# A change to a kernel

A Trainium2 kernel in Tile. Each change is traced through the code before it is run; then its result is given, and at the end why.

## The inputs

From the reference program:

~~~python
D_MODEL = 1024
BATCH = 1
SEQ = 512
DEPTH = 2
GRID_W = 64
CTX_LEN = 256
MLA_HEADS = 4
MLA_Q_RANK = 256
MLA_KV_RANK = 128
MLA_NOPE = 128
MLA_ROPE = 64
MLA_V = 128
MLA_SCALE = (MLA_NOPE + MLA_ROPE) ** -0.5
Q_BLOCK = 128
ROPE_BASE = 10000.0
ML_HEADS = 4
ML_DH = 64
ML_W = ML_HEADS * ML_DH
ML_CHUNK = 128
LRU_W = 256
LRU_BLOCKS = 4
LRU_BD = LRU_W // LRU_BLOCKS
CONV_W = 4
CONV_LEFT = 2
LRU_C = 8.0
D_FF = 4 * D_MODEL
EPS = 1e-6
MLA_IN = MLA_Q_RANK + MLA_KV_RANK + MLA_ROPE
ML_IN = 4 * ML_W + 4 * ML_HEADS
LRU_IN = 2 * LRU_W
D_IN = MLA_IN + ML_IN + LRU_IN
MIX_W = MLA_HEADS * MLA_V + ML_W + LRU_W
kernel_name = "hymba_style_mla_mlstm_rglru_diffusion_trunk"
_drawn_inputs = setup_inputs
def setup_inputs(seed: int = 0) -> dict:
    key = jax.random.key(seed)
    ks = jax.random.split(key, 24)
    L = DEPTH
    nrm = lambda k, shape, s: jax.random.normal(k, shape, jnp.float32) * s
    gk = jax.random.split(ks[11], 4)
    f_bias = jnp.linspace(3.0, 6.0, ML_HEADS, dtype=jnp.float32)
    ml_gate_bias = jnp.concatenate([
        nrm(gk[0], (L, ML_HEADS), 0.1),
        f_bias + nrm(gk[1], (L, ML_HEADS), 0.1),
        nrm(gk[2], (L, ML_HEADS), 0.1),
        f_bias + nrm(gk[3], (L, ML_HEADS), 0.1)], axis=-1)
    a0 = jax.random.uniform(ks[18], (L, 2, LRU_W), jnp.float32, minval=0.9, maxval=0.999)
    return {
        "x": nrm(ks[0], (BATCH, SEQ, D_MODEL), 1.0),
        "c": nrm(ks[1], (BATCH, D_MODEL), 1.0),
        "ctx": nrm(ks[2], (BATCH, CTX_LEN, D_MODEL), 1.0),
        "c_ctx": nrm(ks[3], (D_MODEL,), 1.0),
        "w_mod": nrm(ks[4], (L, D_MODEL, 6 * D_MODEL), 0.5 * D_MODEL ** -0.5),
        "b_mod": nrm(ks[5], (L, 6 * D_MODEL), 0.02),
        "w_in": nrm(ks[6], (L, D_MODEL, D_IN), D_MODEL ** -0.5),
        "mla_g_q": 1.0 + nrm(ks[7], (L, MLA_Q_RANK), 0.1),
        "mla_w_uq": nrm(ks[8], (L, MLA_Q_RANK, MLA_HEADS * (MLA_NOPE + MLA_ROPE)), MLA_Q_RANK ** -0.5),
        "mla_g_kv": 1.0 + nrm(ks[9], (L, MLA_KV_RANK), 0.1),
        "mla_w_ukv": nrm(ks[10], (L, MLA_KV_RANK, MLA_HEADS * (MLA_NOPE + MLA_V)), MLA_KV_RANK ** -0.5),
        "ml_gate_bias": ml_gate_bias,
        "lru_conv_w": nrm(ks[12], (L, CONV_W, LRU_W), CONV_W ** -0.5),
        "lru_conv_b": nrm(ks[13], (L, LRU_W), 0.02),
        "lru_w_a": nrm(ks[14], (L, 2, LRU_BLOCKS, LRU_BD, LRU_BD), LRU_BD ** -0.5),
        "lru_b_a": nrm(ks[15], (L, 2, LRU_W), 0.02),
        "lru_w_x": nrm(ks[16], (L, 2, LRU_BLOCKS, LRU_BD, LRU_BD), LRU_BD ** -0.5),
        "lru_b_x": nrm(ks[17], (L, 2, LRU_W), 0.02),
        "lru_lam": jnp.log(a0) - jnp.log1p(-a0),
        "w_out": nrm(ks[19], (L, MIX_W, D_MODEL), MIX_W ** -0.5),
        "w_ff1": nrm(ks[20], (L, D_MODEL, D_FF), D_MODEL ** -0.5),
        "w_ff2": nrm(ks[21], (L, D_FF, D_MODEL), D_FF ** -0.5),
        "final_g": 1.0 + nrm(ks[22], (D_MODEL,), 0.1),
    }
def setup_inputs(seed=0):
    import zlib
    import numpy as np
    out = dict(_drawn_inputs(seed))
    spreads = {}
    factors = {'mla_g_q': 8.0, 'mla_g_kv': 6.301, 'lru_conv_b': 4.437, 'lru_b_a': 31.519, 'lru_b_x': 8.0}
    for name, (base, spread) in spreads.items():
        noise = np.random.default_rng([zlib.crc32(name.encode()), seed]).standard_normal(out[name].shape)
        drawn = base * np.exp(spread * noise) if base else spread * noise
        out[name] = __import__('jax').numpy.asarray(drawn.astype(out[name].dtype))
    for name, factor in factors.items():
        out[name] = (out[name] * factor).astype(out[name].dtype)
    return out
~~~

## The kernel

This version passes the check below. Parts that the changes do not touch are left out, as marked.

~~~python
from contextlib import ExitStack
import numpy as np
import concourse.bass as bass
import concourse.tile as tile
from concourse import mybir
from concourse._compat import with_exitstack
F32 = mybir.dt.float32
F32R = mybir.dt.float32r
I32 = mybir.dt.int32
AF = mybir.ActivationFunctionType
OP = mybir.AluOpType
AX = mybir.AxisListType
PSUM = bass.MemoryType.PSUM
L = 2
D = 1024
NK = 8
SEQ = 512
CTX = 256
T = CTX + SEQ
NB = T // 128
NF = 32
FB = 4
NMR = 5
EPS = 1e-6
H = 4
NOPE = 128
ROPE = 64
VD = 128
QR = 256
KVR = 128
SCALE = (NOPE + ROPE) ** -0.5
DH = 64
GRID_W = 64
NEG = -1e30
COL_CONVW, COL_CONVB, COL_BA, COL_BX, COL_LAM = 0, 8, 10, 14, 18
COL_GQ, COL_GKV, COL_GB, COL_BMOD = 22, 24, 25, 26
NCOL_L = 74
COL_FG = L * NCOL_L
COL_C = COL_FG + 8
NCOLS = COL_C + 16
CST_ID, CST_COS, CST_SIN, CST_MASK = 0, 128, 128 + SEQ, 128 + 2 * SEQ
NCST = 1408
BOTH = [(0, CTX), (CTX, T)]
LAT = [(CTX, T)]
HALVES = [(CTX, CTX + SEQ // 2), (CTX + SEQ // 2, T)]
PO = 1024 - T
@with_exitstack
def trunk_kernel(ctx, tc, ins, out, dbg=None):
    nc = tc.nc
    dma = nc.sync.dma_start
    act = nc.scalar.activation
    V = nc.vector
    mm = nc.tensor.matmul
    const = ctx.enter_context(tc.tile_pool(name="const", bufs=1))
    wp = ctx.enter_context(tc.tile_pool(name="wp", bufs=3))
    sl = ctx.enter_context(tc.tile_pool(name="sl", bufs=1))
    sp = ctx.enter_context(tc.tile_pool(name="sp", bufs=2))
    pp = ctx.enter_context(tc.tile_pool(name="pp", bufs=1, space=PSUM))
    dp = ctx.enter_context(tc.tile_pool(name="dp", bufs=1, space=bass.MemoryType.DRAM))
    gdma = nc.gpsimd.dma_start
    SLOTS = {"u": 16, "z": 16, "lx": 4, "ls": 4, "aw": 3}
    SB = 3120
    def slot(tag, name, dt=F32, shape=None):
        return view(sl.tile([128, SB // 4], dt, tag=tag, bufs=SLOTS[tag], name=name), shape)
    def view(t, shape):
        if shape is None:
            return t[:, :T]
        n = int(np.prod(shape))
        names = "abcd"[:len(shape)]
        return t[:, :n].rearrange(f"p ({' '.join(names)}) -> p {' '.join(names)}",
                                  **{c: v for c, v in zip(names[1:], shape[1:])})
    def ps2(name="p2"):
        return pp.tile([128, 1024], F32, tag="p2", bufs=3, name=name)
    def ps1(name="p1"):
        return pp.tile([128, 512], F32, tag="p1", bufs=2, name=name)
    def dump(key, ap):
        if dbg is not None and key in dbg:
            dma(dbg[key], ap)
    ident = const.tile([128, 128], F32, name="ident")
    dma(ident, ins["cst"][:, CST_ID:CST_ID + 128])
    cols = const.tile([128, NCOLS], F32, name="cols")
    dma(cols, ins["cols"])
    x = [const.tile([128, T], F32, name=f"x{k}") for k in range(NK)]
    cst = const.tile([128, NCST - 128], F32, name="cst")
    cosT, sinT = cst[:, 0:SEQ], cst[:, SEQ:2 * SEQ]
    mask = cst[:, 2 * SEQ:2 * SEQ + 256].rearrange("p (d t) -> p d t", d=2)
    ones = const.tile([128, 1], F32, name="ones")
    nc.any.memset(ones, 1.0)
    nhalf = const.tile([128, 24], F32, name="nhalf")
    nc.any.memset(nhalf, -0.5)
    fold = const.tile([128, 2], F32, name="fold")
    V.reduce_sum(fold, ident.rearrange("p (j r) -> p r j", j=4)[:, 0:2], axis=AX.X)
    def col(l, c):
        return cols[:, l * NCOL_L + c:l * NCOL_L + c + 1]
    def run(g):
        for _ in g:
            pass
    def chain(*gens):
        for g in gens:
            yield from g
    def until(cond):
        while not cond():
            yield 0.3
    def slow(g, f):
        for c in g:
            yield f * c
    def weave(*gens):
        at = [[0.0, i, g] for i, g in enumerate(gens)]
        while any(e[2] is not filler for e in at):
            e = min(at)
            c = next(e[2], None)
            if c is None:
                at.remove(e)
            else:
                e[0] += c
                yield c
    def split_raw(src, shape):
        raw = wp.tile(shape, F32, tag="raw", bufs=3, name="raw")
        dma(raw, src)
        hi = wp.tile(shape, F32R, tag="whi", name="whi")
        lo = wp.tile(shape, F32R, tag="wlo", name="wlo")
        nc.scalar.copy(hi, raw)
        V.tensor_tensor(lo, raw, hi.bitcast(F32), op=OP.subtract)
        return hi, lo
    def split_act(src, a, b, tag, name, shape=None, tag2=None):
        hi = slot(tag, name + "h", F32R, shape)
        lo = slot(tag2 or tag, name + "l", F32R, shape)
        h, w = (hi[:, a:b], lo[:, a:b]) if shape is None else (hi, lo)
        nc.scalar.copy(h, src)
        V.tensor_tensor(w, src, h.bitcast(F32), op=OP.subtract)
        return hi, lo
    PASSES = ((0, 0), (0, 1), (1, 0))
    def mm3(dst, w, r, first, last):
        for i, (a, b) in enumerate(PASSES):
            mm(dst, w[a], r[b], start=first and i == 0, stop=last and i == 2)
    def dense(ps, wk, rk, segs, M=128):
        n = len(wk)
        for k in range(n):
            for i, (a, b) in enumerate(PASSES):
                for t0, t1 in segs:
                    mm(ps[:M, PO + t0:PO + t1], wk[k][a], rk[k][b][:, t0:t1],
                       start=(k == 0 and i == 0), stop=(k == n - 1 and i == 2))
            yield 1e-3 * (segs[-1][1] - segs[0][0]) * 1.3
    def rsqrt(v, n):
        y = sp.tile([128, 24], F32, tag="rsq", bufs=2, name="rsq")[:, :n]
        nc.gpsimd.tensor_tensor(y, v, nhalf[:, :n], op=OP.pow)
        return y
    class Norm:
        def __init__(self, segs, n, name):
            self.segs, self.n, self.name = segs, n, name
            self.acc = None
        def add(self, c, segs=None):
            a, e = (segs or self.segs)[0][0], (segs or self.segs)[-1][1]
            if self.acc is None:
                self.acc, self.has = slot("z", self.name + "acc"), set()
            if a not in self.has:
                self.has.add(a)
                act(self.acc[:, a:e], c[:, a:e], AF.Square)
            else:
                sq = slot("aw", self.name + "sq")
                act(sq[:, a:e], c[:, a:e], AF.Square)
                V.tensor_tensor(self.acc[:, a:e], self.acc[:, a:e], sq[:, a:e], op=OP.add)
        def columns(self, seg, out=None):
            a, e = seg
            nb = (e - a) // 128
            ps = ps1("nps")
            for i in range(nb):
                mm(ps[:, i:i + 1], self.acc[:, a + 128 * i:a + 128 * i + 128], ones, start=True, stop=True)
            v = sp.tile([128, 24], F32, tag="rsv", bufs=2, name="rsv")
            V.tensor_scalar(v[:, :nb], ps[:, :nb], 1.0 / self.n, EPS, op0=OP.mult, op1=OP.add)
            return ps, rsqrt(v[:, :nb], nb)
        def rinv(self, seg):
            ps, y = self.columns(seg)
            for i in range((seg[1] - seg[0]) // 128):
                mm(ps[:, 128 * i:128 * i + 128], y[:, i:i + 1].to_broadcast([128, 128]), ident, start=True, stop=True)
            return ps[:, :seg[1] - seg[0]]
    cs = const.tile([128, NK, 32], F32, name="cs")
    nc.any.memset(cs, 0.0)
    act(cs[:, :, 0:2], cols[:, COL_C:COL_C + 16].rearrange("p (k r) -> p k r", r=2), AF.Silu)
    modv = [const.tile([128, 6, NK, 2], F32, name=f"mod{l}") for l in range(L)]
    def mod_vec(l, v, pace):
        ps = ps1("modp")
        for k in range(NK):
            w = wp.tile([128, D], F32, tag="raw", bufs=3, name="modw")
            dma(w, ins["w_mod"][k * 128:(k + 1) * 128, v * D:(v + 1) * D])
            for j in range(4):
                mm(ps[32 * j:32 * j + 32, :256], cs[:, k, :], w[:, 256 * j:256 * j + 256],
                   start=(k == 0), stop=(k == NK - 1))
            if k < NK - 1:
                yield pace
        st = sp.tile([128, 256], F32, tag="vw", bufs=2, name="modst")
        V.tensor_copy(st, ps[:, :256])
        pt = ps1("modt")
        for hh in range(2):
            nc.tensor.transpose(pt[:, 128 * hh:128 * hh + 128], st[:, 128 * hh:128 * hh + 128], ident)
        b0 = l * NCOL_L + COL_BMOD + v * NK
        for hh in range(2):
            o = modv[l][:, v].rearrange("p (j e) r -> p e j r", e=2)[:, hh]
            i0 = pt[:, 128 * hh:128 * hh + 128].rearrange("p (j r) -> p j r", j=4)[:, :, 0:2]
            i1 = cols[:, b0:b0 + NK].rearrange("p (j e) -> p e j", e=2)[:, hh].unsqueeze(2).to_broadcast([128, 4, 2])
            V.tensor_tensor(o, i0, i1, op=OP.add)
        if v in (1, 4):
            V.tensor_scalar(modv[l][:, v], modv[l][:, v], 1.0, None, op0=OP.add)
        yield pace
    def mod_rows():
        cb = [[slot("z", "cb", shape=[512]) for _ in range(2)] for _ in range(2)]
        for r in range(2):
            ps = ps2("cbp")
            for k in range(NK):
                mm(ps[:, 128 * k:128 * k + 128], cs[:, k, r:r + 1].to_broadcast([128, 128]), ident, start=True, stop=True)
            for i in range(2):
                nc.scalar.copy(cb[r][i], ps[:, 512 * i:512 * i + 512])
        return cb, slot("z", "modjunk", shape=[512])
    def mod_dot(l, v, pace, rows):
        cb, junk = rows
        acc = sp.tile([128, NK, 2, 2], F32, tag="modacc", bufs=1, name="modacc")
        for m in range(NK):
            w = wp.tile([128, D], F32, tag="raw", bufs=3, name="modw")
            dma(w, ins["w_modT"][6 * l + v - NMR, m])
            for r in range(2):
                for i in range(2):
                    V.scalar_tensor_tensor(junk, w[:, 512 * i:512 * i + 512], 1.0, cb[r][i], op0=OP.mult, op1=OP.mult,
                                           accum_out=acc[:, m, i, r:r + 1])
            yield pace
        o = modv[l][:, v]
        V.tensor_tensor(o, acc[:, :, 0], acc[:, :, 1], op=OP.add)
        b0 = l * NCOL_L + COL_BMOD + v * NK
        V.tensor_tensor(o, o, cols[:, b0:b0 + NK].unsqueeze(2).to_broadcast([128, NK, 2]), op=OP.add)
        if v in (1, 4):
            V.tensor_scalar(o, o, 1.0, None, op0=OP.add)
        yield pace
    def mod_load(l, v, j, tags):
        ws = []
        for i, tag in enumerate(tags):
            w = slot(tag, "modw", shape=[2, 256])
            dma(w, ins["w_mod"][256 * i:256 * i + 256, v * D + 256 * j:v * D + 256 * j + 256]
                .rearrange("(k p) c -> p k c", p=128))
            ws.append(w)
        return ws
    def mod_block(l, v, j, ws):
        ps = ps1("modp")
        for k in range(NK):
            mm(ps[32 * (k % 4):32 * (k % 4) + 32, :256], cs[:, k, :], ws[k // 2][:, k % 2], start=(k < 4), stop=(k >= 4))
        st = sp.tile([128, 256], F32, tag="vw", bufs=2, name="modst")
        V.tensor_copy(st, ps[:, :256])
        pt = ps1("modt")
        b0 = l * NCOL_L + COL_BMOD + v * NK + 2 * j
        for hh in range(2):
            mm(pt[:, 2 * hh:2 * hh + 2], st[:, 128 * hh:128 * hh + 128], fold, start=True, stop=True)
        V.tensor_tensor(modv[l][:, v, 2 * j:2 * j + 2], pt[:, 0:4].rearrange("p (h r) -> p h r", r=2),
                        cols[:, b0:b0 + 2].unsqueeze(2).to_broadcast([128, 2, 2]), op=OP.add)
        if v in (1, 4):
            V.tensor_scalar(modv[l][:, v, 2 * j:2 * j + 2], modv[l][:, v, 2 * j:2 * j + 2], 1.0, None, op0=OP.add)
    def cond(seg):
        return 1 if seg[0] == 0 else 0
    def new_u():
        return [(slot("u", "uh", F32R), slot("u", "ul", F32R)) for _ in range(NK)]
    def modulated(l, v, segs, norm):
        u = new_u()
        for s in segs:
            modulate(l, v, s, norm.rinv(s), range(NK), u)
        return u
    def modulate(l, v, s, rinv, chunks, u):
        r, Q = cond(s), slice(*s)
        for k in chunks:
            xn = slot("aw", "xn")
            scale, shift = [modv[l][:, v + i, k, r:r + 1] for i in (1, 0)]
            V.scalar_tensor_tensor(xn[:, Q], x[k][:, Q], scale, rinv, op0=OP.mult, op1=OP.mult)
            hi, lo = u[k]
            act(hi[:, Q], xn[:, Q], AF.Identity, bias=shift)
            V.scalar_tensor_tensor(lo[:, Q], xn[:, Q], shift, hi[:, Q].bitcast(F32), op0=OP.add, op1=OP.subtract)
    def gated_add(l, v, m, ps, segs):
        for s in segs:
            r = cond(s)
            V.scalar_tensor_tensor(x[m][:, s[0]:s[1]], ps[:, PO + s[0]:PO + s[1]],
                                   modv[l][:, v, m, r:r + 1], x[m][:, s[0]:s[1]],
                                   op0=OP.mult, op1=OP.add)
    def wchunks(hl):
        return [(hl[0][:, k], hl[1][:, k]) for k in range(NK)]
    def out_proj(l, part, y, sweeps, norm=None):
        for segs in sweeps:
            for mp in range(NK // 2):
                w = split_raw(ins["w_outc"][l, part, mp], [128, 2, 4, 128])
                for mi in range(2):
                    m = 2 * mp + mi
                    ps = ps2("outp")
                    yield from dense(ps, [(w[0][:, mi, i], w[1][:, mi, i]) for i in range(4)], y, segs)
                    gated_add(l, 2, m, ps, segs)
                    if norm is not None:
                        norm.add(x[m], segs)
    class First:
        def __init__(self, wks, rk, Ms):
            self.wks, self.rk, self.Ms = wks, rk, Ms
            self.ps = [ps2("first") for _ in wks]
        def step(self, s, k):
            for ps, wk, M in zip(self.ps, self.wks, self.Ms):
                for i, (a, b) in enumerate(PASSES):
                    mm(ps[:M, PO + s[0]:PO + s[1]], wk[k][a][:, :M], self.rk[k][b][:, s[0]:s[1]],
                       start=(k == 0 and i == 0), stop=(k == NK - 1 and i == 2))
    def in_chunk(l, u, c, segs, got, M=128):
        w = wchunks(split_raw(ins["w_inc"][l, c], [128, NK, 128]))
        ps = ps2("inp")
        yield from dense(ps, [(a[:, :M], b[:, :M]) for a, b in w], u, segs, M)
        got(ps)
    def in_gates(l, u, z):
        z["kg"] = slot("z", "kg")
        z["spare"] = [slot("lx", "xp", shape=[SB // 4]) for _ in range(2)]
        z["xb"] = [t[:, :T + 6] for t in z["spare"]]
        for xp in z["xb"]:
            nc.any.memset(xp[:, 0:2], 0.0)
            nc.any.memset(xp[:, CTX + 2:CTX + 5], 0.0)
            nc.any.memset(xp[:, T + 5:T + 6], 0.0)
        w = [wchunks(split_raw(ins["w_inc"][l, c], [128, NK, 128])) for c in range(3)]
        first = First(w, u, [80, 128, 128])
        yield first
        act(z["kg"][:80], first.ps[0][:80, PO:], AF.Identity, bias=col(l, COL_GB)[:80])
        for xp, ps in zip(z["xb"], first.ps[1:]):
            nc.scalar.copy(xp[:, 2:2 + CTX], ps[:, PO:PO + CTX])
            nc.scalar.copy(xp[:, CTX + 5:T + 5], ps[:, PO + CTX:])
    def in_kvq(l, u, z, t0):
        z["kt"] = [slot("z", "kt", shape=[NB, 128]) for _ in range(2)]
        z["vt"] = [slot("z", "vt", shape=[NB, 2, DH + 1]) for _ in range(2)]
        for t in z["vt"]:
            nc.any.memset(t[:, :, :, DH:DH + 1], 1.0)
        for half in range(2):
            ws = [split_raw(ins["w_inkv"][l, half, i], [128, 4, 256]) for i in range(2)]
            for b in range(NB):
                ps = ps2("kvp")
                for k in range(NK):
                    w = ws[k // 4]
# ... lines 331 to 335 left out
                for p in range(2):
                    pv = ps[:, 128 * p:128 * p + 128]
                    if half == 0:
                        nc.scalar.copy(z["kt"][p][:, b], pv)
                    else:
                        nc.scalar.copy(z["vt"][p][:, b, :, 0:DH], pv.rearrange("p (h d) -> p h d", h=2))
        z["q"] = [slot("z", "mlq") for _ in range(2)]
        for c in range(2):
            yield from in_chunk(l, u, 3 + c, BOTH if t0 == 0 else LAT,
                                lambda ps: act(z["q"][c][:, t0:], ps[:, PO + t0:], AF.Copy, scale=DH ** -0.5))
    def in_mla(l, u, z, t0):
        lat = BOTH if t0 == 0 else LAT
        z["ckv"] = slot("z", "ckv")
        def got_kv(ps):
            nc.scalar.copy(z["ckv"], ps[:, PO:])
            norm = Norm(BOTH, KVR, "ckvn")
            norm.add(z["ckv"])
            for s in BOTH:
                V.scalar_tensor_tensor(z["ckv"][:, s[0]:s[1]], z["ckv"][:, s[0]:s[1]], col(l, COL_GKV), norm.rinv(s),
                                       op0=OP.mult, op1=OP.mult)
# ... lines 356 to 358 left out
        for c in range(2):
            def got(ps):
                norm.add(ps[:, PO:])
                g = col(l, COL_GQ + c)
                hi, lo = slot("z", "cqh", F32R), slot("z", "cql", F32R)
                act(hi[:, t0:], ps[:, PO + t0:], AF.Copy, scale=g)
                V.scalar_tensor_tensor(lo[:, t0:], ps[:, PO + t0:], g, hi[:, t0:].bitcast(F32),
                                       op0=OP.mult, op1=OP.subtract)
                z["cq"].append((hi, lo))
            yield from in_chunk(l, u, 10 + c, lat, got)
        qs = sp.tile([128, 2, NB], F32, tag="qsc", bufs=1, name="qsc")
# ... lines 370 to 376 left out
    def in_outgates(l, u, z, t0):
# ... lines 378 to 380 left out
        for c in range(2):
            yield from in_chunk(l, u, 7 + c, lat,
                                lambda ps: act(z["o"][c][:, t0:], ps[:, PO + t0:], AF.Tanh, scale=0.5))
        for c in range(2):
            def got(ps):
                g = slot("aw", "gelu")
                act(g[:, t0:], ps[:, PO + t0:], AF.Gelu_apprx_tanh)
                V.tensor_tensor(z["gb"][c][:, t0:], z["gb"][c][:, t0:], g[:, t0:], op=OP.mult)
                dump(f"yC{c}.{l}", z["gb"][c])
            yield from in_chunk(l, u, 5 + c, lat, got)
    def lru(l, z, t0):
        wl = wp.tile([128, 2, 2, 2, 128], F32, tag="raw", bufs=3, name="lruw")
        dma(wl, ins["w_lru"][l])
        lam = cols[:, l * NCOL_L + COL_LAM:l * NCOL_L + COL_LAM + 4]
        t = sp.tile([128, 6, 4], F32, tag="lrus", bufs=1, name="lrus")
        V.tensor_scalar(t[:, 0], lam, -1.0, None, op0=OP.mult)
        V.tensor_tensor(t[:, 1], t[:, 0], lam, op=OP.max)
        act(t[:, 1], t[:, 1], AF.Exp, scale=-1.0)
        V.tensor_scalar(t[:, 2], t[:, 1], 2.0, None, op0=OP.add)
        V.reciprocal(t[:, 2], t[:, 2])
# ... lines 401 to 410 left out
        hb = sp.tile([128, 8], F32, tag="lrub", bufs=1, name="lrub")
# ... lines 412 to 414 left out
        for c in range(2):
            xp = z["xb"][c]
            xst = slot("lx", "xs", shape=[SB // 4])
            z["spare"].append(xst)
            xs = xst[:, :T]
            w = [col(l, COL_CONVW + 4 * c + j) for j in range(4)]
# ... lines 421 to 428 left out
            for d in range(2):
                for g in range(2):
                    ps = ps2("lrup")
                    for a, b in BOTH:
                        mm(ps[:, PO + a:PO + b], wl[:, g, d, c], xs[:, a:b], start=True, stop=True)
# ... lines 434 to 473 left out
    R = 36
    MY = (1.2, 1.2, 1.0, 1.0)
    def ml_gates(l, z):
        kg = z["kg"]
        def row(tag, name, init=False):
            t = slot(tag, name)[:R]
            if init:
                nc.any.memset(t, 0.0)
            return t
# ... lines 483 to 491 left out
        V.scalar_tensor_tensor(lf, fg, 0.0, lf, op0=OP.min, op1=OP.subtract)
# ... lines 493 to 514 left out
        V.tensor_tensor(r, bb, m, op=OP.subtract)
# ... lines 516 to 526 left out
        P = slice(0, 4)
        V.tensor_copy(w2[P, 0:128], r[P, 0:128])
        V.tensor_tensor(c3(w2[P, 128:]), c3(r[P, 128:]), bc(m[P, 127:T - 1:128], NB - 1), op=OP.add)
        P = slice(32, 36)
# ... lines 531 to 546 left out
        wold = sp.tile([128, 2, 2, NB], F32, tag="wold", bufs=1, name="wold")
# ... lines 548 to 557 left out
        rd = dp.tile([2, 4, T], F32, name=f"r{l}")
# ... lines 559 to 562 left out
    def mlstm(l, z, t0):
        b0 = t0 // 128
        r, colt, wold = z["r"], z["colt"], z["wold"]
        def ccol(i, off, d, h, b):
            c = off + 32 * d + h
            return colt[i][:, b, c:c + 1]
# ... lines 569 to 578 left out
        C = [view(t, [2, NB, DH + 1]) for t in z["spare"][4:6]]
        for i in range(NB - 1):
            for d in range(2):
                b, nb = order[d][i], order[d][i + 1]
                vw = sp.tile([128, H, DH + 1], F32, tag="vw", bufs=2, name="vw")
# ... lines 584 to 604 left out
        B = slice(b0, NB)
# ... lines 606 to 609 left out
        def weights(h, d, w):
            w["w"] = wT = slot("aw", "wT")
            gdma(wT[:, t0:], r[d, h:h + 1, t0:].to_broadcast([128, T - t0]))
            for b in range(b0, NB):
                V.scalar_tensor_tensor(wT[:, 128 * b:128 * b + 128], wT[:, 128 * b:128 * b + 128], ccol(0, 0, d, h, b),
                                       mask[:, d], op0=OP.add, op1=OP.add)
            act(wT[:, t0:], wT[:, t0:], AF.Exp)
        def scores(h):
            p, hp = h // 2, slice(64 * (h % 2), 64 * (h % 2) + 64)
            sT[h] = ps2("sT")
            for b in range(b0, NB):
                bs = slice(128 * b, 128 * b + 128)
                mm(sT[h][:, PO + 128 * b:PO + 128 * b + 128], kT[p][hp, bs], z["q"][p][hp, bs], start=True, stop=True)
        def products(h, d, w):
            p, j = h // 2, h % 2
            hp, wT = slice(64 * j, 64 * j + 64), w["w"]
            w["pi"], w["pn"] = ps1("pi"), ps1("pn")
            for b in range(b0, NB):
                if b != order[d][0]:
                    mm(w["pi"][:, 65 * b:65 * b + 65], z["q"][p][hp, 128 * b:128 * b + 128], C[d][hp, p, b],
                       start=True, stop=True)
            for b in range(b0, NB):
                mm(w["pn"][:, 65 * b:65 * b + 65], wT[:, 128 * b:128 * b + 128], z["vt"][p][:, b, j], start=True, stop=True)
        def output(h, d, w):
            p, j = h // 2, h % 2
            pi, pn, first = w["pi"], w["pn"], order[d][0]
            nd = sp.tile([128, NB, DH + 1], F32, tag="nd", bufs=2, name="nd")
# ... lines 637 to 642 left out
            den = sp.tile([128, NB, 1], F32, tag="den", bufs=2, name="den")
# ... lines 644 to 646 left out
            V.reciprocal(den[:, B], den[:, B])
            rb = den[:, B].to_broadcast([128, nbl, DH])
            if d == 0:
                V.tensor_tensor(hsum[p][:, B, j], nd[:, B, 0:DH], rb, op=OP.mult)
# ... lines 651 to 669 left out
        ms = sp.tile([128, 1, NB, H], F32, tag="hms", bufs=1, name="hms")
        for p in range(2):
            sq = slot("aw", "hsq", shape=[NB, 2, DH])
            act(sq[:, B], hsum[p][:, B], AF.Square)
            V.reduce_sum(ms[:, 0, B, 2 * p:2 * p + 2], sq[:, B], axis=AX.X)
        V.tensor_scalar(ms[:, 0, B], ms[:, 0, B], 4.0 / DH, 4.0 * EPS, op0=OP.mult, op1=OP.add)
        ri = rsqrt(ms[:, 0, B].rearrange("p b h -> p (b h)"), nbl * H).rearrange("p (b h) -> p b h", h=H)
        yield 1.5
        for h in range(H):
            p, j = h // 2, h % 2
            V.tensor_tensor(hsum[p][:, B, j], hsum[p][:, B, j],
                            ri[:, :, h:h + 1].to_broadcast([128, nbl, DH]), op=OP.mult)
            yield 0.4
        for c in range(2):
            pt = ps2("hT")
            for b in range(b0, NB):
                nc.tensor.transpose(pt[:, PO + 128 * b:PO + 128 * b + 128],
                                    hsum[c][:, b].rearrange("p h d -> p (h d)"), ident)
            V.scalar_tensor_tensor(z["o"][c][:, t0:], z["o"][c][:, t0:], 1.0, pt[:, PO + t0:], op0=OP.add, op1=OP.mult)
            dump(f"yB{c}.{l}", z["o"][c])
            yield 1.3
        z["spare"].clear()
    def wsl(w, a):
        return w[0][:, a:a + 128], w[1][:, a:a + 128]
    def mla_keys(l, z):
        kr, sw = [view(t, None) for t in z["spare"][6:8]]
        kg = z["kg"]
        for g in range(2):
            gdma(kr[64 * g:64 * g + 64], kg[0:64])
        for g in range(4):
            gdma(sw[32 * g:32 * g + 32, CTX:], kg[32 * (1 - g % 2):32 * (1 - g % 2) + 32, CTX:])
        z["krsw"] = kr, sw
    def mla_queries(l, z, t0):
        lat = BOTH if t0 == 0 else LAT
        wr = split_raw(ins["w_uqr"][l], [128, 1024])
        wn = split_raw(ins["w_uqn"][l], [128, 1024])
        wuk = split_raw(ins["w_uk"][l], [128, 512])
        z["qr"], z["qk"], qn = [], [], {}
        def rotary(p):
            x0, x1 = ps2("qrp"), ps2("qrp")
            yield from dense(x0, [wsl(wr, 256 * c + 128 * p) for c in range(2)], z["cq"], lat)
            yield from dense(x1, [wsl(wr, 512 + 256 * c + 128 * p) for c in range(2)], z["cq"], LAT)
            xr, sw = slot("aw", "xr"), slot("aw", "sw")
            if t0 == 0:
                nc.scalar.copy(xr[:, :CTX], x0[:, PO:PO + CTX])
            V.tensor_tensor(sw[:, CTX:], x1[:, PO + CTX:], sinT, op=OP.mult)
            V.tensor_tensor(xr[:, CTX:], x0[:, PO + CTX:], cosT, op=OP.mult)
            V.tensor_tensor(xr[:, CTX:], xr[:, CTX:], sw[:, CTX:], op=OP.add)
            for j in range(2):
                a, b = slice(64 * j, 64 * j + 64), slice(64 - 64 * j, 128 - 64 * j)
                t = slot("u", "qr", F32R)
                nc.scalar.copy(t[a, t0:], xr[a, t0:])
                V.tensor_tensor(t[b, t0:], xr[a, t0:], t[a, t0:].bitcast(F32), op=OP.subtract)
                z["qr"].append(t)
        def nope(h):
            ps = ps2("qnp")
            yield from dense(ps, [wsl(wn, 512 * c + 128 * h) for c in range(2)], z["cq"], lat)
            qn[h] = split_act(ps[:, PO + t0:], t0, T, "u", "qn")
        def latent(h):
            ps = ps2("qkp")
            yield from dense(ps, [wsl(wuk, 128 * h)], [qn.pop(h)], lat)
            z["qk"].append(split_act(ps[:, PO + t0:], t0, T, "uuzz"[h], "qk"))
        def tokens():
            pt = ps2("ckvT")
            for b in range(NB):
                nc.tensor.transpose(pt[:, PO + 128 * b:PO + 128 * b + 128], z["ckv"][:, 128 * b:128 * b + 128], ident)
            z["ckvT"] = split_act(pt[:, PO:], 0, T, "u", "ckvT")
            z["ckvn"] = split_act(z["ckv"], 0, T, "u", "ckv")
            yield 1.0
        def keys():
            kr, sw = z["krsw"]
            V.tensor_tensor(sw[:, CTX:], sw[:, CTX:], sinT, op=OP.mult)
            V.tensor_tensor(kr[:, CTX:], kr[:, CTX:], cosT, op=OP.mult)
            V.tensor_tensor(kr[:, CTX:], kr[:, CTX:], sw[:, CTX:], op=OP.add)
            z["kr"] = split_act(kr, 0, T, "z", "krhl")
            dump(f"kr.{l}", kr)
            yield 1.0
        yield from chain(nope(0), rotary(0), latent(0), nope(1), tokens(), rotary(1), latent(1), nope(2), keys(),
                         nope(3), latent(2), latent(3))
    def attention(l, z, t0):
        lat = BOTH if t0 == 0 else LAT
        ckv, ckvT, kr = z["ckvn"], z["ckvT"], z["kr"]
        raw = wp.tile([128, 512], F32, tag="raw", bufs=3, name="raw")
        dma(raw, ins["w_uv"][l])
        wuv = split_act(raw, 0, 512, "u", "wuv")
        z["yA"] = []
        def scores(b):
# ... lines 757 to 759 left out
            S = ps2("S")
            for i, (wa, ra) in enumerate(PASSES):
                for a, e in ks:
                    mm(S[:, PO + a:PO + e], z["qk"][h][wa][:, qs], ckv[ra][:, a:e], start=(i == 0), stop=False)
            for a, e in ks:
                mm(S[:, PO + a:PO + e], z["qr"][h][:, qs], kr[0][:, a:e], start=False, stop=False)
            for a, e in ks:
                mm(S[:, PO + a:PO + e], z["qr"][h][hp, qs], kr[1][hp, a:e], start=False, stop=True)
            Sv = S[:, PO:PO + nkey]
            mx = sp.tile([128, 4], F32, tag="mx", bufs=4, name="mx")
            V.reduce_max(mx[:, 0:1], Sv, axis=AX.X)
            V.tensor_tensor(mx[:, 1:2], mx[:, 0:1], z["qsc"][:, 1, qb:qb + 1], op=OP.mult)
            pr = slot("aw", "pr")
            act(pr[:, :nkey], Sv, AF.Exp, scale=z["qsc"][:, 0, qb:qb + 1], bias=mx[:, 1:2], accum_out=mx[:, 2:3])
            V.reciprocal(mx[:, 3:4], mx[:, 2:3])
            V.tensor_scalar(pr[:, :nkey], pr[:, :nkey], mx[:, 3:4], None, op0=OP.mult)
            b["pr"] = pr
        def transpose(b):
            nkb, qi, pr = b["nkey"] // 128, b["qi"], b["pr"]
            if qi == 0:
                b["g"]["pT"] = [(slot("lx", "pTh", F32R, [3, 256]), slot("ls", "pTl", F32R, [3, 256]))
                                for _ in range((nkb + 2) // 3)]
            pt = ps2("pT")
            for k in range(nkb):
                nc.tensor.transpose(pt[:, PO + 128 * k:PO + 128 * k + 128], pr[:, 128 * k:128 * k + 128], ident)
            ptv = pt[:, PO:PO + 128 * nkb].rearrange("p (b q) -> p b q", q=128)
            for i, (th, tl) in enumerate(b["g"]["pT"]):
                n = min(3, nkb - 3 * i)
                oh = th[:, :n, 128 * qi:128 * qi + 128]
                nc.scalar.copy(oh, ptv[:, 3 * i:3 * i + n])
                V.tensor_tensor(tl[:, :n, 128 * qi:128 * qi + 128], ptv[:, 3 * i:3 * i + n], oh.bitcast(F32),
                                op=OP.subtract)
        def values(b):
# ... lines 793 to 797 left out
            for k in range(nkb):
                pT = g["pT"][k // 3]
                mm3(py[:, :256], wsl(ckvT, 128 * k), (pT[0][:, k % 3], pT[1][:, k % 3]), k == 0, k == nkb - 1)
            nc.scalar.copy(ol[0][:, g0:g0 + 256], py[:, :256])
            V.tensor_tensor(ol[1][:, g0:g0 + 256], py[:, :256], ol[0][:, g0:g0 + 256].bitcast(F32), op=OP.subtract)
            if b["last"]:
                ps = ps2("yA")
                run(dense(ps, [wsl(wuv, VD * b["h"])], [ol], lat))
                z["yA"].append(split_act(ps[:, PO + t0:], t0, T, "zuuz"[b["h"]], "yA"))
        blocks = []
        for h in range(H):
            head = {}
            for s0, s1 in lat:
                for g0 in range(s0, s1, 256):
                    g = {"g0": g0}
                    for qi in range(2):
                        q0 = g0 + 128 * qi
                        blocks.append({"h": h, "hp": slice(64 * (h % 2), 64 * (h % 2) + 64), "qs": slice(q0, q0 + 128),
                                       "nkey": CTX if s0 == 0 else T, "g": g, "qi": qi, "head": head,
                                       "last": q0 + 128 == T})
        n = len(blocks)
        for i in range(n + 2):
            if i < n:
                scores(blocks[i])
                yield 2.0 * blocks[i]["nkey"] / T
            yield from until(lambda: not z["spare"])
            if 0 <= i - 1 < n:
                transpose(blocks[i - 1])
                yield 1.2 * blocks[i - 1]["nkey"] / T
            if 0 <= i - 2 < n and blocks[i - 2]["qi"] == 1:
                values(blocks[i - 2])
                yield 1.9 * blocks[i - 2]["nkey"] / T + blocks[i - 2]["last"]
    def mlp(l, segs, sweeps, u, norm):
        t0 = segs[0][0]
        flat = [s for sw in sweeps for s in sw]
        def act2(f, ps):
            t = slot("aw", "hrelu")
            act(t[:, t0:], ps[:, PO + t0:], AF.Relu)
            act(t[:, t0:], t[:, t0:], AF.Square)
            hi = slot("z", "hh", F32R)
            lo = slot("lx" if f % 2 else "ls", "hl", F32R)
            V.tensor_copy(hi[:, t0:], t[:, t0:])
            V.tensor_tensor(lo[:, t0:], t[:, t0:], hi[:, t0:].bitcast(F32), op=OP.subtract)
            return hi, lo
        def ff1(f):
            hs = []
            if f == 0:
                first = First([wchunks(split_raw(ins["w_ff1c"][l, i], [128, NK, 128])) for i in range(3)], u, [128] * 3)
                for s in flat:
                    for k in range(NK):
                        first.step(s, k)
                hs = [act2(f, ps) for ps in first.ps]
            for i in range(len(hs), FB):
                w = wchunks(split_raw(ins["w_ff1c"][l, f * FB + i], [128, NK, 128]))
                ps = ps2("ff1")
                yield from dense(ps, w, u, segs)
                hs.append(act2(f, ps))
            h[f] = hs
        def ff2(f):
            for sg in sweeps if f == NF // FB - 1 else [segs]:
                for mp in range(NK // 2):
                    w = split_raw(ins["w_ff2c"][l, f, mp], [128, 2, FB, 128])
                    for mi in range(2):
                        m = 2 * mp + mi
                        ps = ps2("ff2")
                        yield from dense(ps, [(w[0][:, mi, i], w[1][:, mi, i]) for i in range(FB)], h[f], sg)
                        gated_add(l, 5, m, ps, sg)
                        if f == NF // FB - 1:
                            norm.add(x[m], sg)
        h = {}
        yield from ff1(0)
        for f in range(1, NF // FB):
            yield from ff1(f)
            yield from ff2(f - 1)
            del h[f - 1]
        yield from ff2(NF // FB - 1)
    tags = iter(["z"] * 13 + ["ls"] * 4 + ["lx"] * 2 + ["z"] * 13)
    mod_loads = lambda j: [mod_load(0, v, j, [next(tags) for _ in range(4)]) for v in range(2)]
    mod_blocks = lambda j: [mod_block(0, v, j, modw[j][v]) for v in range(2)]
    modw = {0: mod_loads(0)}
    mod_blocks(0)
    norm = Norm(BOTH, D, "n1")
    for k in range(NK):
        dma(x[k][:, :CTX], ins["ctxT"][:, k])
        dma(x[k][:, CTX:], ins["xT"][:, k])
        norm.add(x[k])
    filler = None
    for l in range(L):
        last = l == L - 1
# ... lines 887 to 890 left out
        if l == 0:
# ... lines 892 to 896 left out
            for s in BOTH:
                nc.scalar.copy(rinv[:, s[0]:s[1]], norm.rinv(s))
            for j in range(4):
                for s in BOTH:
                    modulate(l, 0, s, rinv[:, s[0]:s[1]], (2 * j, 2 * j + 1), u)
                if j < 2:
                    modw[j + 2] = mod_loads(j + 2)
                if j < 3:
                    mod_blocks(j + 1)
                for k in (2 * j, 2 * j + 1):
                    for s in BOTH:
                        first.step(s, k)
            dma(cst, ins["cst"][:, 128:])
        else:
            u = modulated(l, 0, BOTH, norm)
            g = in_gates(l, u, z)
            first = next(g)
            for s in BOTH:
                for k in range(NK):
                    first.step(s, k)
        run(g)
        filler = chain(*[mod_vec(0, v, 2.2) for v in range(2, 5)]) if l == 0 else None
        side = [filler] if filler else []
        run(weave(in_kvq(l, u, z, t0), ml_gates(l, z), lru(l, z, t0), *side))
        run(chain(*side))
        def ybc():
            y = [split_act(t[:, t0:], t0, T, tg, "yBC") for t, tg in zip(z["o"] + z["gb"], "zzzz")]
            yield from out_proj(l, 1, y, [segs])
        run(weave(chain(in_mla(l, u, z, t0), in_outgates(l, u, z, t0), mla_queries(l, z, t0), attention(l, z, t0)),
                  chain(mlstm(l, z, t0), until(lambda: "yA" in z), slow(ybc(), 3.0))))
        norm = Norm(segs, D, "n2")
        run(out_proj(l, 0, z["yA"], sweeps, norm))
        dump(f"xmid{l}", x[0])
        u = modulated(l, 3, [s for sw in sweeps for s in sw], norm)
        norm = Norm(segs, D, "n1")
        if l == 0:
            rows = mod_rows()
            filler = chain(mod_dot(0, 5, 5.0, rows), *[mod_dot(1, v, 8.0, rows) for v in range(6)])
        else:
            filler = None
        side = [filler] if filler else []
        run(weave(mlp(l, segs, sweeps, u, norm), *side))
        run(chain(*side))
        dump(f"xend{l}", x[0])
    for s in HALVES:
        rinv = norm.rinv(s)
        for k in range(NK):
            o = slot("aw", "o")
            V.scalar_tensor_tensor(o[:, s[0]:s[1]], x[k][:, s[0]:s[1]], cols[:, COL_FG + k:COL_FG + k + 1],
                                   rinv, op0=OP.mult, op1=OP.mult)
            dma(out[:, k, s[0] - CTX:s[1] - CTX], o[:, s[0]:s[1]])
def _layout(i):
    f = np.float32
    A = np.ascontiguousarray
    a = {}
    a["xT"] = A(i["x"][0].T.reshape(NK, 128, SEQ).transpose(1, 0, 2))
    a["ctxT"] = A(i["ctx"][0].T.reshape(NK, 128, CTX).transpose(1, 0, 2))
    wm = i["w_mod"].reshape(L, D, 6, D)
    a["w_mod"] = A(wm[0, :, :NMR].reshape(D, NMR * D))
    a["w_modT"] = A(wm.transpose(0, 2, 3, 1).reshape(L * 6, NK, 128, D)[NMR:])
    w = i["w_in"]
    cq, ckv, kr = w[:, :, :256], w[:, :, 256:384], w[:, :, 384:448]
    mq, mk, mv, mo, mg = (w[:, :, 448:704], w[:, :, 704:960], w[:, :, 960:1216], w[:, :, 1216:1472],
                          w[:, :, 1472:1488])
    xb, gb = w[:, :, 1488:1744], w[:, :, 1744:2000]
    pad = np.zeros((L, D, 48), f)
    g = np.concatenate([kr, mg, pad, xb, mq, gb, mo, ckv, cq], axis=2)
    a["w_inc"] = A(g.reshape(L, NK, 128, 12, 128).transpose(0, 3, 2, 1, 4))
    kv = np.stack([mk, mv], axis=1)
    a["w_inkv"] = A(kv.reshape(L, 2, 2, 4, 128, 256).transpose(0, 1, 2, 4, 3, 5))
    a["w_outc"] = A(i["w_out"].reshape(L, 2, 4, 128, NK // 2, 2, 128).transpose(0, 1, 4, 3, 5, 2, 6))
    a["w_ff1c"] = A(i["w_ff1"].reshape(L, NK, 128, NF, 128).transpose(0, 3, 2, 1, 4))
    a["w_ff2c"] = A(i["w_ff2"].reshape(L, NF // FB, FB, 128, NK // 2, 2, 128).transpose(0, 1, 4, 3, 5, 2, 6))
    uq = i["mla_w_uq"].reshape(L, 2, 128, H, NOPE + ROPE)
    rows = lambda w: w.reshape(L, 2, 128, -1).transpose(0, 2, 1, 3).reshape(L, 128, -1)
    a["w_uqn"] = A(rows(uq[..., :NOPE]))
    ukv = i["mla_w_ukv"].reshape(L, KVR, H, NOPE + VD)
    ukT = ukv[..., :NOPE].transpose(0, 3, 2, 1).reshape(L, NOPE, H * KVR)
    a["w_uk"] = A(ukT)
    ur = uq[..., NOPE:]
    us = np.concatenate([ur[..., ROPE // 2:], ur[..., :ROPE // 2]], axis=-1)
    a["w_uqr"] = A(np.concatenate([rows(ur), rows(us)], axis=-1))
    a["w_uv"] = A(ukv[..., NOPE:]).reshape(L, KVR, H * VD)
    wl = np.zeros((L, 128, 2, 2, 2, 128), f)
    for gi, nm in enumerate(("lru_w_a", "lru_w_x")):
        for d in range(2):
            for b in range(4):
                o = 64 * (b % 2)
                wl[:, o:o + 64, gi, d, b // 2, o:o + 64] = i[nm][:, d, b]
    a["w_lru"] = wl
    c = np.zeros((128, NCOLS), f)
    for l in range(L):
        o = l * NCOL_L
        c[:, o + COL_CONVW:o + COL_CONVW + 8] = i["lru_conv_w"][l].reshape(4, 2, 128).transpose(2, 1, 0).reshape(128, 8)
        c[:, o + COL_CONVB:o + COL_CONVB + 2] = i["lru_conv_b"][l].reshape(2, 128).T
        for nm, cc in (("lru_b_a", COL_BA), ("lru_b_x", COL_BX), ("lru_lam", COL_LAM)):
            c[:, o + cc:o + cc + 4] = i[nm][l].reshape(4, 128).T
        c[:, o + COL_GQ:o + COL_GQ + 2] = i["mla_g_q"][l].reshape(2, 128).T
        c[:, o + COL_GKV] = i["mla_g_kv"][l]
        c[64:80, o + COL_GB] = i["ml_gate_bias"][l]
        c[:, o + COL_BMOD:o + COL_BMOD + 48] = i["b_mod"][l].reshape(48, 128).T
    c[:, COL_FG:COL_FG + 8] = i["final_g"].reshape(8, 128).T
    cc = np.stack([i["c"][0].reshape(8, 128).T, i["c_ctx"].reshape(8, 128).T], axis=-1)
    c[:, COL_C:COL_C + 16] = cc.reshape(128, 16)
    a["cols"] = c
    k = np.zeros((128, NCST), f)
    k[:, CST_ID:CST_ID + 128] = np.eye(128)
    half = ROPE // 2
    fr = (1.0 / (f(10000.0) ** (np.arange(0, half, 2, dtype=f) / f(half)))).astype(f)
    t = np.arange(SEQ)
    ang = np.concatenate([(t // GRID_W).astype(f)[:, None] * fr, (t % GRID_W).astype(f)[:, None] * fr], axis=1)
    co, si = np.cos(ang).astype(f).T, np.sin(ang).astype(f).T
    k[:, CST_COS:CST_COS + SEQ] = np.tile(co, (4, 1))
    k[:, CST_SIN:CST_SIN + SEQ] = np.concatenate([-si, si, -si, si], axis=0)
    s = np.arange(128)
    k[:, CST_MASK:CST_MASK + 128] = np.where(s[:, None] > s[None, :], NEG, 0)
    k[:, CST_MASK + 128:CST_MASK + 256] = np.where(s[:, None] < s[None, :], NEG, 0)
    a["cst"] = k
    return a
def kernel(**inputs):
    import concourse.bacc as bacc
    from concourse.bass_utils import run_bass_kernel_spmd
    arrays = _layout({k: np.asarray(v) for k, v in inputs.items()})
    nc = bacc.Bacc("TRN2", target_bir_lowering=False, num_devices=1)
    aps = {k: nc.dram_tensor(f"in_{k}", v.shape, mybir.dt.from_np(v.dtype), kind="ExternalInput").ap()
           for k, v in arrays.items()}
    out = nc.dram_tensor("out_T", (128, NK, SEQ), F32, kind="ExternalOutput").ap()
    with tile.TileContext(nc) as tc:
        trunk_kernel(tc, aps, out)
    r = run_bass_kernel_spmd(nc, [{f"in_{k}": v for k, v in arrays.items()}], core_ids=[0])
    o = np.asarray(r.results[0]["out_T"])
    return np.ascontiguousarray(o.transpose(1, 0, 2).reshape(D, SEQ).T)[None]
~~~

## The check

Each version is built for the chip and then run in the instruction-level simulator with its race detector on. The run must end, and the outputs must be finite and agree with the reference within bounds. A version can fail by a data race, a semaphore race, a deadlock, NaN or inf, wrong values, a read of memory that it has not written, or a refusal by the build. The simulator fills memory that was never written with NaN and refuses most reads of bytes that still belong to an earlier tile. Tile gives a tile its slot at its first write; tiles of one tag take their slots in the order in which the code first writes them, while other ready work may be reordered; a deadlock over slots is found when the kernel is built.

## Change 1, to the kernel above

~~~diff
--- before.py
+++ after.py
@@ -202,24 +202,24 @@
         if v in (1, 4):
             V.tensor_scalar(modv[l][:, v], modv[l][:, v], 1.0, None, op0=OP.add)
         yield pace
-    def mod_rows():
-        cb = [[slot("z", "cb", shape=[512]) for _ in range(2)] for _ in range(2)]
+    def mod_rows(rows):
         for r in range(2):
-            ps = ps2("cbp")
-            for k in range(NK):
-                mm(ps[:, 128 * k:128 * k + 128], cs[:, k, r:r + 1].to_broadcast([128, 128]), ident, start=True, stop=True)
             for i in range(2):
-                nc.scalar.copy(cb[r][i], ps[:, 512 * i:512 * i + 512])
-        return cb, slot("z", "modjunk", shape=[512])
+                c = slot("z", "cb", shape=[512])
+                dma(c, ins["crow"][r:r + 1, 512 * i:512 * i + 512].to_broadcast([128, 512]))
+                act(c, c, AF.Silu)
+                rows.append(c)
+        rows.append(slot("z", "modjunk", shape=[512]))
+        yield 1.0
     def mod_dot(l, v, pace, rows):
-        cb, junk = rows
+        junk = rows[4]
         acc = sp.tile([128, NK, 2, 2], F32, tag="modacc", bufs=1, name="modacc")
         for m in range(NK):
             w = wp.tile([128, D], F32, tag="raw", bufs=3, name="modw")
             dma(w, ins["w_modT"][6 * l + v - NMR, m])
             for r in range(2):
                 for i in range(2):
-                    V.scalar_tensor_tensor(junk, w[:, 512 * i:512 * i + 512], 1.0, cb[r][i], op0=OP.mult, op1=OP.mult,
+                    V.scalar_tensor_tensor(junk, w[:, 512 * i:512 * i + 512], 1.0, rows[2 * r + i], op0=OP.mult, op1=OP.mult,
                                            accum_out=acc[:, m, i, r:r + 1])
             yield pace
         o = modv[l][:, v]
@@ -930,8 +930,8 @@
         u = modulated(l, 3, [s for sw in sweeps for s in sw], norm)
         norm = Norm(segs, D, "n1")
         if l == 0:
-            rows = mod_rows()
-            filler = chain(mod_dot(0, 5, 5.0, rows), *[mod_dot(1, v, 8.0, rows) for v in range(6)])
+            rows = []
+            filler = chain(mod_rows(rows), mod_dot(0, 5, 6.0, rows), *[mod_dot(1, v, 8.0, rows) for v in range(6)])
         else:
             filler = None
         side = [filler] if filler else []
@@ -999,6 +999,7 @@
     cc = np.stack([i["c"][0].reshape(8, 128).T, i["c_ctx"].reshape(8, 128).T], axis=-1)
     c[:, COL_C:COL_C + 16] = cc.reshape(128, 16)
     a["cols"] = c
+    a["crow"] = np.stack([i["c"][0], i["c_ctx"]])
     k = np.zeros((128, NCST), f)
     k[:, CST_ID:CST_ID + 128] = np.eye(128)
     half = ROPE // 2
~~~

### Trace

1. The diff, hunk by hunk.
- `mod_rows(rows)` becomes a generator. It fills the list `rows` with four tag-"z" tiles (`cb`, 512 columns), loaded from `ins["crow"]` and put through Silu in place, then the "z" tile `modjunk`, and ends with `yield 1.0`. The `ps2("cbp")` matmuls and copies go.
- `mod_dot` takes `junk = rows[4]` and multiplies by `rows[2 * r + i]`.
- In the layer-0 driver, `rows = []`, and the filler becomes `chain(mod_rows(rows), mod_dot(0, 5, 6.0, rows), ...)`. The pace of `mod_dot(0, 5)` goes from 5.0 to 6.0.
- `_layout` adds `a["crow"]`, shape (2, 1024).

2. New input. `i["c"][0]` and `i["c_ctx"]` both have 1024 entries in fp32, so the stack is [2, 1024], and `kernel` makes a DRAM tensor for every key of `_layout`. The slice `[r:r + 1, 512 * i:512 * i + 512]` is [1, 512], broadcast to 128 partitions with a zero step on the source only. The Trainium skill (DMA: Bandwidth & Descriptors) allows a repeated source element and forbids only repeated destinations. fp32 to fp32 on `nc.sync` is a plain copy with no cast. This operand is legal.

3. Are the values the same? Before, `cs[:, k, r:r+1].to_broadcast` times `ident` spread Silu of entry 128k+p of row r over all partitions. Now row r comes straight from DRAM and `act(c, c, AF.Silu)` follows on the same tile. Append order is r=0,i=0; r=0,i=1; r=1,i=0; r=1,i=1, which gives index 2r+i. `w_modT` rows run along D, as before. The numbers agree up to how Silu rounds, and it is the same function.

4. Is `rows[4]` there when read? `mod_dot` contains `yield`, so its body does not run when `chain` receives it. `chain` exhausts `mod_rows` first, and by then `rows` has five entries. No IndexError arises.

5. Tag "z", 16 slots. Four of the five tiles, the `cb` ones, are now first written after mlp's first entry instead of before it. In that entry `First.step` runs with no yield and `act2` makes three `hh` tiles. The steady load is h[f-1] and h[f], 8 tiles, plus 5, plus one "n1acc" late: 14 of 16. The tiles of earlier phases (yBC, yA, n2acc) have their last readers earlier in the code. No slot cycle is visible.

6. PSUM. Dropping "cbp" removes two uses of tag p2 and the PE and ACT work around them. No wait that another buffer relied on went with them, because Tile derives the dependencies of the new `dma` and `act` from the tiles.

7. The moved schedule. Who writes `modv[0][:, 5]`? `mod_loads` and `mod_blocks` cover v=0,1 and `mod_vec(0, v, 2.2)` covers v=2..4. Only `mod_dot(0, 5, ...)` covers v=5, in `V.tensor_tensor(o, acc[:, :, 0], acc[:, :, 1], op=OP.add)` after its eight-trip loop. The reader is `gated_add(l, 5, m, ps, sg)` in `ff2`, through `modv[l][:, v, m, r:r + 1]`. Tile takes dependencies from the order in which Python traces the instructions, so the write must be traced before the read. `weave` alone decides that order.

8. The filler's clock, from `weave`: each entry starts at 0.0 and adds what it yields.
- At 0.0: `mod_rows`, yields 1.0.
- At 1.0: `mod_dot` m=0, yields 6.0. At 7.0: m=1. At 25.0: m=4. At 43.0: m=7, yields 6.0.
- At 49.0: the write of `modv[0][:, 5]` is traced.
With the old code m=0 ran at 0.0, m=7 at 35.0 and the write at 40.0.

9. The mlp clock at layer 0. `dense` yields `1e-3 * (segs[-1][1] - segs[0][0]) * 1.3` per k. The assignment of `segs` is among the omitted lines, but layer 1 starts with `modulated(l, 0, BOTH, norm)` on that `norm = Norm(segs, D, "n1")`, and context rows need updating, so the span is 0 to 768 and each yield is 0.9984.
- `ff1(0)`: three chunks through `First` (no yields), one through `dense`, 8 yields.
- `ff1(1)`: four chunks, 32 yields; the total is 40 yields, 39.94.
- `ff2(0)`, mp=0, mi=0: `dense` over FB=4, 4 yields; the total is 44 yields, 43.93.
The generator resumes at 43.93 and traces `gated_add(0, 5, 0, ...)`.

10. Does the write come first? In the old code 40.0 < 43.93, so yes, by about four units. Now 49.0 > 43.93. At that moment the entries are mlp at 43.93 and the filler at 49.0 (m=7 already taken at 43.0), so `min(at)` picks mlp. The read of `modv[0][:, 5, 0, 1:2]` and `[..., 0:1]` is traced with no earlier writer of those columns.

11. The next reads: m=1 comes after 48 yields, 47.92, also before 49.0. m=2 comes after 52 yields, 51.92, after the write. So two output chunks of f=0 take an unwritten gate, and the later ones are right.

12. Can anything still order them? Tile tracks RAW from earlier accesses; here the write is later, so it becomes a WAR edge and `mod_dot`'s add is held back until those reads finish. The outcome is therefore fixed on every schedule. `modv` is a `const` tile whose slot was taken at the v=0,1 writes, so the bytes belong to the tile but columns v=5 were never written. There is no memset of `modv`.

13. Consequence: `x[0] = ps * gate + x[0]` with a NaN-filled gate, and x[1] likewise, which would then spread to everything after. The root is the read of unwritten bytes; NaN is how it shows.

14. Remaining places. v=0..5 of layer 1 are consumed only in layer 1, after `run(chain(*side))` has drained the filler. `attention`, `ml_gates` and the other partly omitted functions do not touch `modv[0][:, 5]` in the printed lines.

15. Weighing: the new operands, slots and index order close. The pace of 6.0 plus the extra 1.0 moves the only writer of layer 0's v=5 gate behind its first two readers, with certainty. The forecast is a failure by a read of never-written memory, with NaN as its visible form.

Verdict before the run: it reads memory that it has not written, or goes out of bounds (chance of passing: 4 in 100).

### Result

The version read memory that it had not written, or went out of bounds.

~~~text
RuntimeError: Attempt to read data for sbuf tensor mod0_94 (id: 21) accessed memory that's uninitialized
~~~

## Why change 1 failed

Another version passed the same check. Against the failing version:

~~~diff
--- before.py
+++ after.py
@@ -846,6 +846,7 @@
                 for s in flat:
                     for k in range(NK):
                         first.step(s, k)
+                        yield 4e-3 * (s[1] - s[0])
                 hs = [act2(f, ps) for ps in first.ps]
             for i in range(len(hs), FB):
                 w = wchunks(split_raw(ins["w_ff1c"][l, f * FB + i], [128, NK, 128]))
~~~

`gated_add(l, 5, m, ps, sg)` reads `modv[0][:, 5]`, whose only writer is `mod_dot(0, 5, 6.0, rows)`. Tile orders accesses as they are traced, and `weave` decides that order by the yielded costs.

The filler yields 1.0 in `mod_rows` and then 6.0 for each of eight trips, so its add is traced at 49.0; before the change it was 8 × 5.0 = 40.0. With `segs` spanning 768 columns (its assignment is left out, but the version before the change passed, and a span of 512 would have put its first read at 29.3, before the write at 40.0), each `dense` yield is 0.9984. The mlp reaches its first `gated_add` after 8 + 32 + 4 = 44 yields, at 43.93. The read is traced before any write, which fits the uninitialized `mod0_94`; the message names no column, but `mod_blocks` and `mod_vec` write v=0 to 4 before this point, so v=5 is what remains.

The repair's `yield 4e-3 * (s[1] - s[0])` adds 8 × 4e-3 × 768 = 24.58 inside the `First` loops and moves the first read to about 68.5, after 49.0. This cures the order, but only through the margin between the yielded costs.

The deciding rule comes from the code and from Tile's tracing order. A chip would be harmed too (not run): the code scales chunks 0 and 1 by whatever bytes lie there.

The trace in hindsight. The forecast was right. Steps 8 to 10 decided it; recounted, 49.0 against 43.93 now and 40.0 before hold, as do the reads at 47.92 and 51.92 in step 11. Steps 13 and 15 are false in "NaN is how it shows" and "with NaN as its visible form": the message shows the simulator refusing the read itself. Step 9 rested on the left-out assignment of `segs`; the result agrees with a span of 768. No fault in the `crow` load or the list order was reported before the stop, and the passing version keeps those lines, which settles them for the simulator. The passing version traces the first writes of the "z" tiles in another order, so it does not test the order in step 5; the failing version reached its run, though, so its build found no deadlock over slots.

To carry over. When a change alters the yielded paces or adds a stage to a generator that is woven with another, recount on both clocks whether each producer's write is still traced before its first reader.
